# A change to a kernel

A Trainium2 kernel in raw Bass. Each change is traced through the code before it is run; then its result is given, and at the end why.

## The inputs

From the reference program:

~~~python
D_MODEL = 1024
BATCH = 1
SEQ = 512
DEPTH = 1
PLE_DIM = 256
ATTN_HEADS = 8
ATTN_HEAD_DIM = 64
ATTN_WIDTH = ATTN_HEADS * ATTN_HEAD_DIM
Q_BLOCK = 128
CONV_WIDTH = ATTN_WIDTH
CONV_K = 3
N_BRANCH = 2
PEER_HEADS = 8
PEER_NKEYS = 128
PEER_N_EXPERTS = PEER_NKEYS * PEER_NKEYS
PEER_QDIM = 256
PEER_HALF = PEER_QDIM // 2
PEER_TOPK = 16
TOKEN_CHUNK = 128
EPS = 1e-6
IN_SIZES = [ATTN_WIDTH, ATTN_WIDTH, ATTN_WIDTH, ATTN_HEADS,
            CONV_WIDTH, CONV_WIDTH, CONV_WIDTH, D_MODEL, D_MODEL]
IN_TOTAL = sum(IN_SIZES)
IN_SPLITS = np.cumsum(IN_SIZES)[:-1].tolist()
kernel_name = "fox_shortconv_peer_hybrid"
_drawn_inputs = setup_inputs
def setup_inputs(seed: int = 0) -> dict:
    key = jax.random.key(seed)
    ks = jax.random.split(key, 20)
    D = D_MODEL
    f32 = jnp.float32
    nrm = lambda k, shape, s: jax.random.normal(k, shape, f32) * s
    return {
        "x": nrm(ks[0], (BATCH, SEQ, D), 1.0),
        "p": nrm(ks[1], (DEPTH, BATCH, SEQ, PLE_DIM), 1.0),
        "g_mix": 1.0 + nrm(ks[2], (DEPTH, D), 0.02),
        "w_in": nrm(ks[3], (DEPTH, D, IN_TOTAL), D ** -0.5),
        "b_f": jax.random.uniform(ks[4], (DEPTH, ATTN_HEADS), f32, 1.0, 6.0),
        "conv_w": nrm(ks[5], (DEPTH, CONV_K, CONV_WIDTH), CONV_K ** -0.5),
        "w_branch": nrm(ks[6], (DEPTH, N_BRANCH, ATTN_WIDTH, D), ATTN_WIDTH ** -0.5),
        "w_out": nrm(ks[7], (DEPTH, D, D), D ** -0.5),
        "g_ffn": 1.0 + nrm(ks[8], (DEPTH, D), 0.02),
        "w_peer_q": nrm(ks[9], (DEPTH, D, PEER_HEADS, PEER_QDIM), D ** -0.5),
        "peer_k1": nrm(ks[10], (DEPTH, PEER_HEADS, PEER_NKEYS, PEER_HALF), PEER_HALF ** -0.5),
        "peer_k2": nrm(ks[11], (DEPTH, PEER_HEADS, PEER_NKEYS, PEER_HALF), PEER_HALF ** -0.5),
        "peer_u": nrm(ks[12], (DEPTH, PEER_N_EXPERTS, D), D ** -0.5),
        "peer_v": nrm(ks[13], (DEPTH, PEER_N_EXPERTS, D), PEER_HEADS ** -0.5),
        "g_ple": 1.0 + nrm(ks[14], (DEPTH, D), 0.02),
        "w_ple_gate": nrm(ks[15], (DEPTH, D, D), D ** -0.5),
        "w_ple_proj": nrm(ks[16], (DEPTH, PLE_DIM, D), PLE_DIM ** -0.5),
        "g_final": 1.0 + nrm(ks[17], (D,), 0.02),
    }
def setup_inputs(seed=0):
    import zlib
    import numpy as np
    out = dict(_drawn_inputs(seed))
    spreads = {}
    factors = {'g_ple': 42.925, 'g_final': 8.249}
    for name, (base, spread) in spreads.items():
        noise = np.random.default_rng([zlib.crc32(name.encode()), seed]).standard_normal(out[name].shape)
        drawn = base * np.exp(spread * noise) if base else spread * noise
        out[name] = __import__('jax').numpy.asarray(drawn.astype(out[name].dtype))
    for name, factor in factors.items():
        out[name] = (out[name] * factor).astype(out[name].dtype)
    return out
~~~

## The kernel

This version passes the check below. Parts that the changes do not touch are left out, as marked.

~~~python
from contextlib import ExitStack
import concourse.bass as bass
from concourse import mybir
F32 = mybir.dt.float32
F32R = mybir.dt.float32r
BF16 = mybir.dt.bfloat16
U32 = mybir.dt.uint32
ALU = mybir.AluOpType
ACT = mybir.ActivationFunctionType
AX = mybir.AxisListType
P = 128
T = 512
TT = T // P
D = 1024
DC = D // P
HEADS = 8
PAIRS = HEADS // 2
HD = 64
# ... lines 19 to 21 left out
PH = 8
NK = 128
TOPK = 16
HK = PH * TOPK
EPS = 1e-6
MASKED = -3.0e38
UW = 1024
# ... lines 29 to 34 left out
U_PQ = U_OUT + DC
N_PQ = 2 * PH
U_DENSE = U_PQ + N_PQ
# ... lines 38 to 59 stand in the diff
for _i in range(PAIRS):
    MIX += ["C", "x"] + (["q", "k"] if _i < PAIRS - 1 else []) + ["B"]
# ... lines 62 to 69 left out
GT = 32
CH = T // GT
QUAD = 4
QUADS = DENSE // QUAD
CHUNKS = DENSE // GT
HOTS = 4
HOTS = 4
def quad_chunks(q):
    gated = (NK - ROUTE_U - TAIL_U) * DC
    return [ROUTE_U * DC + gated * min(k, QUADS) // QUADS for k in (q, q + 1)]
def units_ended(q):
    a, b = quad_chunks(q)
    return range(a // DC, b // DC)
# ... lines 83 to 96 stand in the diff
CHOSEN_AT = (9, 15, 21)
def peer_block_kernel(nc, xT, pT, stream, w_f, b_f, conv_w, gains, keysT, gate_dram, gelu_dram, outT):
    ctx = ExitStack()
    with ctx:
        def sb(name, shape, dt, where=ctx):
            return where.enter_context(nc.sbuf_tensor(name, shape, dt))
        score_dram = nc.dram_tensor("score_dram", (NK, P, T), F32, kind="Internal").ap()
# ... lines 104 to 111 stand in the diff
        ones = sb("ones", [P, P], F32)
        mean_w = sb("mean_w", [P, 1], F32)
        eps = sb("eps", [P, 1], F32)
        factor = sb("factor", [P, TT], F32)
        ident = sb("ident", [P, P], F32)
        iota_nk = sb("iota_nk", [P, NK], F32)
        iota_k = sb("iota_k", [P, TOPK], BF16)
        gain = sb("gain", [P, 4, DC], F32)
# ... lines 120 to 159 left out
        mix.close()
        gout = sb("gout", [P, 4, T], F32)
        sq1 = gout[:, 0:2, :]
        hf1 = gout[:, 2:4, :]
        score_at = sb("score_at", [P, HK], U32)
        row_at = sb("row_at", [P, HK], U32)
        pick_g = sb("pick_g", [P, HK], F32)
        picked = sb("picked", [P, HK], F32)
        pick_w = sb("pick_w", [P, HK], F32)
        rt = ExitStack()
        i1T = sb("i1T", [P, DENSE], F32, rt)
        i2T = sb("i2T", [P, DENSE], F32, rt)
        gT = sb("gT", [P, DENSE], F32, rt)
        gT_h = sb("gT_h", [P, DENSE], F32R, rt)
        gT_l = sb("gT_l", [P, DENSE], F32R, rt)
        rs = ExitStack()
# ... lines 176 to 190 left out
        gs = ExitStack()
# ... lines 192 to 194 left out
        gs.close()
        rt.close()
# ... lines 197 to 225 stand in the diff
        unit_used = sem("unit_used")
# ... lines 227 to 236 left out
        h_ready = sem("h_ready")
# ... lines 238 to 277 left out
        quad_out = sem("quad_out")
        stage_out = [sem(f"stage_out{i}") for i in range(2)]
        score_kept = [sem(f"score_kept{i}") for i in range(4)]
        early_done = sem("early_done")
        low_own = sem("low_own")
        picks_in = [sem(f"picks_in{i}") for i in range(BATCHES)]
        rows_in = [sem(f"rows_in{i}") for i in range(ROWS)]
        pick_ready = sem("pick_ready")
# ... lines 286 to 294 stand in the diff
        wcopy = sem("wcopy")
        rows_ready = sem("rows_ready")
# ... lines 297 to 308 stand in the diff
            return sum(k in "qkC" for k in MIX[:m])
# ... lines 310 to 316 left out
        def wait_low(eng, n):
            if low_by_dve(n):
                eng.wait_ge(low_own, lows_before(n + 1, True))
            else:
                eng.wait_ge(lo_done, lows_before(n + 1, False))
        @block.sync
        def _(sp):
            for i in range(4):
                sp.dma_start(x[:, 2 * i:2 * i + 2, :], xT[2 * i:2 * i + 2].rearrange("c p t -> p c t")).then_inc(x_in[i], 16)
            def load_gates(g):
                if g >= GATE_BUFS:
                    sp.wait_ge(w_done, GB * (g - GATE_BUFS + 1))
                elif g == 0:
                    for par in range(2):
                        sp.wait_ge(stage_out[par], 16 * (CHUNKS // 2))
                blocks = slice(GB * g, GB * (g + 1))
                sp.dma_start(gate[:, g % GATE_BUFS],
                             gate_dram[CH - CHUNKS:, :, blocks, :].rearrange("c b a t -> b c a t")).then_inc(gate_in[g % GATE_BUFS], 16)
            def load_scores(h):
                if h >= SCORE_BUFS:
                    sp.wait_ge(gelu_done, SC * (h - SCORE_BUFS + 1))
                for b in range(SC * h, SC * (h + 1)):
                    sp.wait_ge(score_kept[b % 4], 16 * (b // 4 + 1))
                sp.dma_start(score_in[:, h % SCORE_BUFS],
                             score_dram[SC * h:SC * (h + 1), :, P:].rearrange("a b t -> b a t")).then_inc(score_back[h % SCORE_BUFS], 16)
            for n in range(N_UNITS):
                m = n - U_V0
                if m in (-3, 2):
# ... lines 345 to 366 stand in the diff
            nc.gpsimd.memset(ones[:], 1.0).then_inc(consts, 1)
            nc.gpsimd.memset(eps[:], EPS).then_inc(consts, 1)
            nc.gpsimd.memset(ident[:], 0.0).then_inc(consts, 1)
# ... lines 370 to 384 left out
            def low(n):
                if low_by_dve(n):
                    return
                pool.wait_ge(hi_done, n + 1)
                nc.gpsimd.tensor_tensor(wl[:, n % SL, :], raw[:, n % RAW, :], wh[:, n % SL, :].bitcast(F32),
                                        ALU.subtract).then_inc(lo_done, 1)
# ... lines 391 to 405 left out
            for n in range(U_DENSE + NK - TAIL_U + SL, U_V0 + SL):
                low(n)
            score_list = score_dram.rearrange("u e t -> (u e t)").unsqueeze(1)
            row_list = stream.rearrange("n p w -> (n p) w")
            def pick(k):
                nc.gpsimd.indirect_dma_start(picked[:, k:k + 1], None, score_list,
                                             bass.IndirectOffsetOnAxis(ap=score_at[:, k:k + 1], axis=0)).then_inc(picks_in[k // BATCH], 16)
# ... lines 413 to 421 stand in the diff
                pool.wait_ge(score_kept[i], 16 * (NK // 4))
            for k in range(BATCH):
                pick(k)
            for step in range(NK):
                if U_V0 + SL + step < N_UNITS:
                    low(U_V0 + SL + step)
# ... lines 428 to 434 left out
        def _(pe):
            def three(out, ah, al, bh, bl, start, stop):
                nc.tensor.matmul(out, ah, bh, start=start, stop=False)
                nc.tensor.matmul(out, ah, bl, start=False, stop=False)
                return nc.tensor.matmul(out, al, bh, start=False, stop=stop)
            def w(part, n, c):
                return part[:, n % SL, c * P:(c + 1) * P]
            def project(n, bank, c0=0, c1=DC):
                for c in range(c0, c1):
                    if c == 0:
                        wait_low(pe, n)
                    last = three(psum[bank][:], w(wh, n, c), w(wl, n, c), hh[:, c, :], hl[:, c, :], c == 0, c == DC - 1)
                if c1 == DC:
                    last.then_inc(unit_used, 1)
                return last
            def project_pair(n, bank, chunks_ready, before):
                wait_low(pe, n + 1)
                for c in range(DC):
                    pe.wait_ge(chunks_ready, before + c + 1)
                    for k in range(2):
                        last = three(psum[bank + k][:], w(wh, n + k, c), w(wl, n + k, c), hh[:, c, :], hl[:, c, :],
                                     c == 0, c == DC - 1)
                        if c == DC - 1:
                            last.then_inc(unit_used, 1)
            def norm_sums(k):
# ... lines 460 to 463 left out
                for tt in range(TT):
                    cols = slice(tt * P, (tt + 1) * P)
# ... lines 466 to 590 left out
            def score_chunk(u, c, which):
                if c == 0 and which == 0:
                    if u < 2:
                        pe.wait_ge(pq_out, N_PQ)
# ... lines 595 to 602 stand in the diff
            def chosen_transposed(r):
                tt = TILE_ORDER[r]
                for k in range(3):
                    pe.wait_ge(chosen_ready, 3 * r + k + 1)
                    nc.tensor.transpose(psum[4 + k][:, tt * P:(tt + 1) * P], chosen[:, r % 2, k, :], ident[:]).then_inc(chT_ready, 1)
# ... lines 608 to 615 left out
            def token_gates(q, k):
                bank = psum[2 + 2 * (q % 3) + k // 2]
# ... lines 618 to 622 left out
            for q in range(QUADS):
                if q >= 3:
                    pe.wait_ge(quad_out, q - 2)
                pe.wait_ge(hot_ready, q + 1)
                first, last = quad_chunks(q)
                for n in range(3 * (last - first)):
# ... lines 629 to 682 stand in the diff
                act.dma_start(dst[:], src).then_inc(const_in, 16)
            def high(n):
                act.wait_ge(raw_in[n % RAW], 16 * (n // RAW + 1))
                nc.scalar.activation(wh[:, n % SL, :], raw[:, n % RAW, :], ACT.Copy).then_inc(hi_done, 1)
            def next_high(n):
                if n + SL < N_UNITS:
                    act.wait_ge(unit_used, n + 1)
                    high(n + SL)
            def square(k, sqb, c):
                if c >= 2:
                    act.wait_ge(sq_used, DC * k + c - 1)
                nc.scalar.activation(sqb[:, c % 2, :], x[:, c, :], ACT.Square).then_inc(sq_ready, 1)
            def root(k):
                act.wait_ge(sum_ready, k + 1)
                nc.scalar.activation(factor[:], psum[6][:, 0:TT], ACT.Sqrt, bias=eps[:]).then_inc(std_ready, 1)
            def norm(k, hfb, highs=()):
                root(k)
                for c in range(DC):
                    act.wait_ge(hf_ready, DC * k + c + 1)
                    nc.scalar.activation(hh[:, c, :], hfb[:, c % 2, :], ACT.Copy).then_inc(hh_ready, 1)
                    for after, n in highs:
                        if after == c:
                            high(n)
# ... lines 706 to 848 left out
            for q in range(QUADS):
                chunk, k = divmod(q, GT // QUAD)
                act.wait_ge(quad_done, q + 1)
                if k == 0 and chunk >= 2:
                    act.wait_ge(stage_out[chunk % 2], 16 * (chunk // 2))
                for half in range(2):
                    parts = psum[2 + 2 * (q % 3) + half][:].rearrange("p (t s a) -> p t s a", t=2, s=2)
                    at = QUAD * k + 2 * half
                    out = nc.scalar.activation(stage[:, chunk % 2, :, at:at + 2].rearrange("p a t -> p t a"),
                                               parts[:, :, 0, :], ACT.Copy)
                out.then_inc(high_out, 1)
                for u in units_ended(q):
                    scores_out(u)
# ... lines 862 to 927 stand in the diff
            def mark(ins):
                chain[0] += 1
                ins.then_inc(dve_own, 1)
            def link(ins):
                mark(ins)
                dve.wait_ge(dve_own, chain[0])
            def add_square(k, sqb, c):
                dve.wait_ge(sq_ready, DC * k + c + 1)
                if c == 0:
                    nc.vector.tensor_copy(rstd[:], sqb[:, 0, :]).then_inc(sq_used, 1)
                else:
                    dve.wait_ge(sq_used, DC * k + c)
                    nc.vector.tensor_tensor(rstd[:], rstd[:], sqb[:, c % 2, :], ALU.add).then_inc(sq_used, 1)
            def norm(k, hfb):
# ... lines 942 to 1117 left out
            def one_hots(q):
                at = slice(QUAD * q, QUAD * (q + 1))
# ... lines 1120 to 1126 left out
                nc.vector.tensor_tensor(hot1[:, q % HOTS, :, 0, :], equal.bitcast(F32),
                                        gT_h[:, at].bitcast(F32).unsqueeze(2).to_broadcast([P, QUAD, NK]),
                                        ALU.mult).then_inc(high_ready, 1)
            for q in range(HOTS):
                one_hots(q)
            for q in range(QUADS):
# ... lines 1133 to 1137 left out
                for half in range(2):
                    parts = psum[2 + 2 * (q % 3) + half][:].rearrange("p (t s a) -> p t s a", t=2, s=2)
                    at = QUAD * k + 2 * half
# ... lines 1141 to 1146 stand in the diff
                dve.wait_ge(gelu_done, b + 1)
# ... lines 1148 to 1227 stand in the diff
        return w.reshape(k // P, P, n // P, P).transpose(2, 1, 0, 3).reshape(n // P, P, -1)
    q, k, v, _, B, C, xc, ga, gc = np.split(w_in, np.cumsum([CW, CW, CW, HEADS, CW, CW, CW, D]), axis=1)
    vt = v.reshape(4, 2, P, CW).transpose(0, 2, 1, 3).reshape(4, P, UW)
    parts = {n: tiles(a) for n, a in (("q", q), ("k", k), ("C", C), ("x", xc), ("B", B))}
    at = dict.fromkeys(parts, 0)
# ... lines 1233 to 1238 left out
    for dc in range(DC):
# ... lines 1240 to 1251 left out
    emb = w_ple_proj.reshape(2, P, 2, 4, P).transpose(2, 1, 3, 0, 4).reshape(2, P, UW)
    for half in range(2):
# ... lines 1254 to 1277 left out
    outT = nc.dram_tensor("outT", (DC, P, T), F32, kind="ExternalOutput").ap()
# ... lines 1279 to 1281 left out
~~~

## The check

Each version is built for the chip and then run in the instruction-level simulator with its race detector on. The run must end, and the outputs must be finite and agree with the reference within bounds. A version can fail by a data race, a semaphore race, a deadlock, NaN or inf, wrong values, a read of memory that it has not written, or a refusal by the build. The simulator fills memory that was never written with NaN and refuses most reads of bytes that still belong to an earlier tile. The race detector takes semaphore waits and drains, with what follows from them, as order. Queue order serves between TensorE's matmuls and transposes, except in the row-tile case below; on another engine it does not order a compute instruction's write after an earlier compute instruction's read, whatever the distance. It also counts as data races, when nothing orders them, two engines on one PSUM bank and 32-partition quadrant, reads included; two matmuls from different row tiles of one tiling mode into one bank and quadrant; and two Pool instructions in which different Q7 cores both read or both write the same 16 partitions, the cores being counted from each operand's start partition. A wait on an engine's compute instruction covers its earlier compute instructions. Most reads of SBUF or PSUM bytes last written under another tensor's name are refused, padding included.

## Change 1, to the kernel above

~~~diff
--- before.py
+++ after.py
@@ -38,22 +38,25 @@
 GB = 8
 GROUPS = NK // GB
 EARLY = GROUPS - 1
-HB = 4
 DENSE = T - P
 GATE_BUFS = 2
-SC = 2
-SCORE_BUFS = 3
+SC = 1
+SCORE_BUFS = 6
+LOW_LAG = 2
 ROUTE_U = 32
 TAIL_U = 18
-GELU_BANKS = 3
-OUT_BANKS = 3
+LAST = 4
+RING = 8
 TILE_ORDER = (1, 2, 3, 0)
 BATCH = 16
 BATCHES = HK // BATCH
-ROWS = 4
+ROWS = 8
+ROW_LAG = 5
 U_V0 = U_DENSE + NK
 U_PLE = U_DENSE + 2 * NK
-N_UNITS = U_PLE + DC + 2
+U_GATE = U_PLE + 3
+N_UNITS = U_GATE + DC
+END_ORDER = (1, 2, 0, 3)
 RAW = 4
 SL = 8
 MIX = ["q", "k"]
@@ -83,14 +86,11 @@
 def picks_at(step):
     return [k for k in range(BATCH, HK) if (k - BATCH) * 7 // 8 == step]
 def rows_at(step):
-    return [k for k in range(HK) if 1 + k * 7 // 8 == step]
+    return [k for k in range(HK) if 2 + k * 7 // 8 == step]
 def batch_at(step):
-    return [b for b in range(BATCHES) if 2 + BATCH * 7 // 8 * b == step]
-COPY_STEP = 117
-TURN_STEP = 119
-ADD_STEP = 120
+    return [b for b in range(BATCHES) if 5 + BATCH * 7 // 8 * b == step]
 def low_by_dve(n):
-    return U_V0 + SL <= n < U_PLE and n % 3 == 0
+    return U_V0 + SL <= n < U_PLE and n % 3 != 0
 def lows_before(n, by_dve):
     return sum(low_by_dve(k) == by_dve for k in range(n))
 EXP_AT = (7, 13, 18, 23)
@@ -104,8 +104,11 @@
         def sem(name):
             return ctx.enter_context(nc.semaphore(name))
         x = sb("x", [P, DC, T], F32)
-        hh = sb("hh", [P, DC, T], F32R)
-        hl = sb("hl", [P, DC, T], F32R)
+        tokens = ExitStack()
+        hh = sb("hh", [P, DC, T], F32R, tokens)
+        hl = sb("hl", [P, DC, T], F32R, tokens)
+        tokens.close()
+        rows = sb("rows", [P, ROWS, D], F32)
         raw = sb("raw", [P, RAW, UW], F32)
         wh = sb("wh", [P, SL, UW], F32R)
         wl = sb("wl", [P, SL, UW], F32R)
@@ -197,29 +200,32 @@
         ex = ExitStack()
         gate = sb("gate", [P, GATE_BUFS, CHUNKS, GB, GT], F32, ex)
         score_in = sb("score_in", [P, SCORE_BUFS, SC, DENSE], F32, ex)
-        act_h = [sb("act_h", [P, GB, DENSE], F32R, ex), hh[:, :, 0:DENSE]]
-        act_l = [sb("act_l", [P, GB, DENSE], F32R, ex), hl[:, :, 0:DENSE]]
-        rows_ex = sb("rows_ex", [P, 2, D], F32, ex)
-        vrow = [gout[:, 0:2, :].rearrange("p a t -> p (a t)"), gout[:, 2:4, :].rearrange("p a t -> p (a t)"),
-                rows_ex[:, 0, :], rows_ex[:, 1, :]]
+        act_h = sb("act_h", [P, RING, DENSE], F32R, ex)
+        act_l = sb("act_l", [P, RING, DENSE], F32R, ex)
+        sparse_sum = sb("sparse_sum", [P, D], F32, ex)
+        scaled = sb("scaled", [P, TT, P], F32, ex)
         ex.close()
         pl = ExitStack()
-        sq2 = sb("sq2", [P, 2, T], F32, pl)
         hf2 = sb("hf2", [P, 2, T], F32, pl)
-        pt = sb("pt", [P, 2, T], F32, pl)
-        pt_h = sb("pt_h", [P, 2, T], F32R, pl)
-        pt_l = sb("pt_l", [P, 2, T], F32R, pl)
         sg = sb("sg", [P, 2, T], F32, pl)
         upd = sb("upd", [P, 2, T], F32, pl)
-        outb = sb("outb", [P, DC, T], F32, pl)
+        emb1 = sb("emb1", [P, TT, T], F32, pl)
+        squares = sb("squares", [P, D], F32, pl)
+        outb = sb("outb", [P, 4, T], F32, pl)
         pl.close()
-        psum = [ctx.enter_context(nc.psum_tensor(f"bank{b}", [P, T], F32)) for b in range(6)]
-        picked_sum = ctx.enter_context(nc.psum_tensor("bank67", [P, D], F32))
-        psum += [picked_sum[:, 0:T], picked_sum[:, T:D]]
+        emb = [gout, emb1]
+        ssq2 = sb("ssq2", [P, TT], F32)
+        std2 = sb("std2", [P, TT], F32)
+        ssq3 = sb("ssq3", [P, 2, TT], F32)
+        bias3 = sb("bias3", [P, TT], F32)
+        std3 = sb("std3", [P, TT], F32)
+        spare = sb("spare", [P, 1], F32)
+        xt = [sparse_sum[:]] + [x[:, 2 * t:2 * t + 2, :].rearrange("p a t -> p (a t)") for t in range(1, TT)]
+        pairs = [ctx.enter_context(nc.psum_tensor(f"pair{b}", [P, D], F32)) for b in range(4)]
+        psum = [pairs[b // 2][:, b % 2 * T:(b % 2 + 1) * T] for b in range(8)]
         x_in = [sem(f"x_in{i}") for i in range(4)]
         const_in = sem("const_in")
         keys_in = sem("keys_in")
-        p_in = sem("p_in")
         raw_in = [sem(f"raw_in{i}") for i in range(RAW)]
         hi_done = sem("hi_done")
         lo_done = sem("lo_done")
@@ -286,9 +292,28 @@
         pick_gelu = sem("pick_gelu")
         pick_weight = sem("pick_weight")
         row_added = sem("row_added")
+        x_turned = sem("x_turned")
         sum_copied = sem("sum_copied")
-        sum_turned = sem("sum_turned")
-        o_ready = sem("o_ready")
+        v_done = sem("v_done")
+        x_copied = sem("x_copied")
+        squared2 = sem("squared2")
+        std2_ready = sem("std2_ready")
+        diag2_ready = sem("diag2_ready")
+        turned2 = sem("turned2")
+        hf2_ready = sem("hf2_ready")
+        hh2_ready = sem("hh2_ready")
+        hl2_ready = sem("hl2_ready")
+        emb_ready = sem("emb_ready")
+        emb_out = sem("emb_out")
+        gate_ready = sem("gate_ready")
+        sg_ready = sem("sg_ready")
+        upd_ready = sem("upd_ready")
+        x3_ready = sem("x3_ready")
+        squared3 = sem("squared3")
+        bias_ready = sem("bias_ready")
+        std3_ready = sem("std3_ready")
+        diag3_ready = sem("diag3_ready")
+        turned3 = sem("turned3")
         score_back = [sem(f"score_back{i}") for i in range(SCORE_BUFS)]
         gate_in = [sem(f"gate_in{i}") for i in range(GATE_BUFS)]
         gelu_done = sem("gelu_done")
@@ -297,12 +322,8 @@
         wf_split = sem("wf_split")
         w_done = sem("w_done")
         wsplit = sem("wsplit")
-        o_out = sem("o_out")
-        pp_split = sem("pp_split")
-        ple_sig = sem("ple_sig")
-        ple_out = sem("ple_out")
         out_ready = sem("out_ready")
-        stored = sem("stored")
+        stored = [sem(f"stored{i}") for i in range(4)]
         dve_own = sem("dve_own")
         block = ctx.enter_context(nc.Block())
         def by_act(m):
@@ -345,22 +366,30 @@
                     load_gates((m + 3) // 5)
                 if 8 < m < NK and m % GB == GB - 4 and m // GB + 1 < GROUPS:
                     load_gates(m // GB + 1)
-                if -2 <= m < NK - 2 and m % SC == 0:
-                    load_scores((m + 2) // SC)
+                if -3 <= m < NK - 3:
+                    load_scores(m + 3)
                 if n >= RAW:
                     wait_low(sp, n - RAW)
-                if U_V0 <= n < U_PLE:
-                    g, dp, hb = m // GB, m % GB // 2, m % 2
-                    first = U_V0 + GB * g + HB * hb
-                    part = stream[first:first + HB, :, 2 * P * dp:2 * P * (dp + 1)]
-                    sp.dma_start(raw[:, n % RAW, :].rearrange("p (j d) -> p j d", j=HB),
-                                 part.rearrange("j p d -> p j d")).then_inc(raw_in[n % RAW], 16)
+                if n == U_PLE:
+                    sp.dma_start(raw[:, n % RAW, :].rearrange("p (k t) -> p k t", k=2), pT).then_inc(raw_in[n % RAW], 16)
+                elif U_PLE < n < U_GATE:
+                    sp.dma_start(raw[:, n % RAW, :], stream[U_PLE + 5 * (n - U_PLE - 1)]).then_inc(raw_in[n % RAW], 16)
+                elif n >= U_GATE:
+                    half, kk = divmod(n - U_GATE, 4)
+                    first = U_PLE + 5 * half + 1
+                    part = stream[first:first + 4, :, 2 * P * kk:2 * P * (kk + 1)]
+                    sp.dma_start(raw[:, n % RAW, :].rearrange("p (j w) -> p j w", j=4),
+                                 part.rearrange("j p w -> p j w")).then_inc(raw_in[n % RAW], 16)
                 else:
                     sp.dma_start(raw[:, n % RAW, :], stream[n]).then_inc(raw_in[n % RAW], 16)
-            for c in range(DC):
-                sp.wait_ge(out_ready, c + 1)
-                sp.dma_start(outT[c], outb[:, c, :]).then_inc(stored, 16)
-            sp.wait_ge(stored, 16 * DC)
+            for i, tile in enumerate(END_ORDER):
+                for half in range(2):
+                    k = 2 * i + half
+                    sp.wait_ge(out_ready, k + 1)
+                    sp.dma_start(outT[4 * half:4 * (half + 1), :, tile * P:(tile + 1) * P].rearrange("c p t -> p c t"),
+                                 outb[:, k % 4, :].rearrange("p (c t) -> p c t", c=4)).then_inc(stored[k % 4], 16)
+            for i in range(4):
+                sp.wait_ge(stored[i], 32)
         @block.gpsimd
         def _(pool):
             nc.gpsimd.memset(mean_w[:], 1.0 / D).then_inc(consts, 1)
@@ -413,9 +442,10 @@
             def fetch_row(k):
                 if k >= ROWS:
                     pool.wait_ge(row_added, k - ROWS + 1)
-                nc.gpsimd.indirect_dma_start(vrow[k % ROWS], None, row_list,
+                nc.gpsimd.indirect_dma_start(rows[:, k % ROWS, :], None, row_list,
                                              bass.IndirectOffsetOnAxis(ap=row_at[:, k:k + 1], axis=0)).then_inc(rows_in[k % ROWS], 16)
             pool.wait_ge(pick_ready, 3)
+            pool.wait_ge(unit_used, U_V0)
             for par in range(2):
                 pool.wait_ge(stage_out[par], 16 * (CHUNKS // 2))
             for i in range(4):
@@ -595,8 +625,8 @@
                     else:
                         pe.wait_ge(early_done, u - 1)
                     wait_low(pe, U_DENSE + u)
-                weights, tokens = ((wh, hh), (wh, hl), (wl, hh))[which]
-                last = nc.tensor.matmul(psum[u % 2][:], w(weights, U_DENSE + u, c), tokens[:, c, :],
+                weights, halves = ((wh, hh), (wh, hl), (wl, hh))[which]
+                last = nc.tensor.matmul(psum[u % 2][:], w(weights, U_DENSE + u, c), halves[:, c, :],
                                         start=c == 0 and which == 0, stop=c == DC - 1 and which == 2)
                 if c == DC - 1 and which == 2:
                     last.then_inc(unit_used, 1)
@@ -629,54 +659,117 @@
                     score_chunk(*divmod(first + n // 3, DC), n % 3)
                     if n % 2 == 1 and n < 2 * QUAD:
                         token_gates(q, n // 2)
+            def turn_x(tile, pair):
+                for c in range(DC):
+                    last = nc.tensor.matmul(pairs[pair][:, c * P:(c + 1) * P], x[:, c, tile * P:(tile + 1) * P], ident[:],
+                                            start=c % 4 == 0, stop=tile == 0 and c % 4 == 3)
+                return last
             for u in range(NK - TAIL_U, NK):
                 for c in range(DC):
                     for which in range(3):
                         score_chunk(u, c, which)
-            pe.wait_ge(quad_out, QUADS)
-            pe.wait_ge(early_done, NK)
-            for p in range(NK):
-                if p == TURN_STEP:
+                if u == NK - TAIL_U + 1:
+                    pe.wait_ge(quad_out, QUADS)
+                    turn_x(0, 2).then_inc(x_turned, 1)
+                    turn_x(1, 1)
+                elif u == NK - TAIL_U + 5:
                     pe.wait_ge(sum_copied, 1)
-                    for dc in range(DC):
-                        last = nc.tensor.transpose(picked_sum[:, dc * P:(dc + 1) * P], vrow[0][:, dc * P:(dc + 1) * P], ident[:])
-                    last.then_inc(sum_turned, 1)
-                g, dp, hb = p // GB, p % GB // 2, p % 2
-                wait_low(pe, U_V0 + p)
+                    turn_x(2, 2)
+            def block_values(b, tile):
+                at = slice((tile - 1) * P, tile * P)
+                for half in range(2):
+                    cols = slice(half * T, (half + 1) * T)
+                    last = three(pairs[tile][:, cols], act_h[:, b % RING, at], act_l[:, b % RING, at],
+                                 wh[:, (U_V0 + b) % SL, cols], wl[:, (U_V0 + b) % SL, cols], False, b == NK - 1)
+                return last
+            for b in range(NK - LAST):
+                wait_low(pe, U_V0 + b)
+                pe.wait_ge(wsplit, b + 1)
+                for tile in range(1, TT):
+                    if b == 0 and tile == TT - 1:
+                        pe.wait_ge(wsplit, RING)
+                        turn_x(tile, tile)
+                    last = block_values(b, tile)
+                last.then_inc(unit_used, 1)
+            def turn_scaled(tile, pair):
+                for c in range(DC):
+                    last = nc.tensor.matmul(pairs[pair][:, c * P:(c + 1) * P], xt[tile][:, c * P:(c + 1) * P], scaled[:, tile, :],
+                                            start=True, stop=True)
+                return last
+            def turn2(i):
+                tile = END_ORDER[i]
+                pe.wait_ge(diag2_ready, tile + 1)
+                if i >= 2:
+                    pe.wait_ge(hf2_ready, 2 * (i - 1))
+                elif i == 0:
+                    pe.wait_ge(wsplit, NK)
+                turn_scaled(tile, i % 2).then_inc(turned2, 1)
+            for tile in range(1, TT):
+                for b in range(NK - LAST, NK):
+                    if tile == 1:
+                        wait_low(pe, U_V0 + b)
+                        pe.wait_ge(wsplit, b + 1)
+                    last = block_values(b, tile)
+                    if tile == TT - 1:
+                        last.then_inc(unit_used, 1)
+                    elif b == NK - 1:
+                        last.then_inc(v_done, 1)
+                if tile > 1:
+                    pe.wait_ge(x_copied, tile - 1)
+                    turn2(tile - 2)
+            pe.wait_ge(row_added, HK)
+            turn2(2)
+            def weights(part, n, parts, k, order):
+                return part[:, n % SL, :].rearrange(order, j=4, k=parts)[:, k]
+            def embedding(half, tile):
+                i = TT * half + tile
+                if i >= 2:
+                    pe.wait_ge(emb_out, i - 1)
+                bank = psum[4 + i % 2].rearrange("p (j w) -> p j w", j=4)
                 for k in range(2):
-                    o = DC * g + 2 * dp + k
-                    if hb == 0 and o >= OUT_BANKS:
-                        pe.wait_ge(o_out, o - OUT_BANKS + 1)
-                    for j in range(HB):
-                        b = GB * g + HB * hb + j
-                        if dp == 0 and k == 0:
-                            pe.wait_ge(wsplit, b + 1)
-                        last = three(psum[o % OUT_BANKS][:, 0:DENSE], w(wh, U_V0 + p, 2 * j + k), w(wl, U_V0 + p, 2 * j + k),
-                                     act_h[g % 2][:, b % GB, :], act_l[g % 2][:, b % GB, :],
-                                     hb == 0 and j == 0, hb == 1 and j == HB - 1)
-                    if k == 0 and hb == 1:
-                        last.then_inc(o_ready, 1)
-                last.then_inc(unit_used, 1)
-            pe.wait_ge(pp_split, 4)
+                    at = slice(k * T + tile * P, k * T + (tile + 1) * P)
+                    n = U_PLE + 1 + half
+                    last = three(bank, wh[:, U_PLE % SL, at], wl[:, U_PLE % SL, at],
+                                 weights(wh, n, 2, k, "p (j k w) -> p k j w"), weights(wl, n, 2, k, "p (j k w) -> p k j w"),
+                                 k == 0, k == 1)
+                last.then_inc(emb_ready, 1)
+            pe.wait_ge(x_copied, 2)
             for half in range(2):
-                emb = U_PLE + 5 * half
-                wait_low(pe, emb)
-                for k4 in range(4):
-                    if half == 1:
-                        pe.wait_ge(ple_out, k4 + 1)
-                    elif k4 == 0:
-                        pe.wait_ge(o_out, DC * GROUPS - 2)
-                    for k in range(2):
-                        last = three(psum[2 + k4][:], w(wh, emb, 2 * k4 + k), w(wl, emb, 2 * k4 + k),
-                                     pt_h[:, k, :], pt_l[:, k, :], k == 0, k == 1)
-                last.then_inc(unit_used, 1)
+                wait_low(pe, U_PLE + 1 + half)
+                for tile in range(TT):
+                    embedding(half, tile)
                 if half == 0:
-                    norm_sums(2)
-                    project_pair(emb + 1, 0, h_ready, 2 * DC)
-                for dc in range(2 if half == 0 else 4, 4 * half + 4):
-                    pe.wait_ge(ple_out, dc - 1)
-                    project(emb + 1 + dc % 4, dc % 2)
-            norm_sums(3)
+                    pe.wait_ge(x_copied, 3)
+                    turn2(3)
+            def ple_gate(half, i):
+                tile, step = END_ORDER[i], TT * half + i
+                cols = slice(tile * P, (tile + 1) * P)
+                if half == 0:
+                    pe.wait_ge(hl2_ready, 2 * (i + 1))
+                if step >= 2:
+                    pe.wait_ge(sg_ready, step - 1)
+                bank = psum[6 + step % 2].rearrange("p (j w) -> p j w", j=4)
+                for c in range(DC):
+                    n = U_GATE + 4 * half + c // 2
+                    if i == 0 and c % 2 == 0:
+                        wait_low(pe, n)
+                    last = three(bank, hh[:, c, cols], hl[:, c, cols],
+                                 weights(wh, n, 2, c % 2, "p (j k w) -> p k j w"), weights(wl, n, 2, c % 2, "p (j k w) -> p k j w"),
+                                 c == 0, c == DC - 1)
+                last.then_inc(gate_ready, 1)
+            def turn3(i):
+                pe.wait_ge(diag3_ready, i + 1)
+                if i >= 2:
+                    pe.wait_ge(out_ready, 2 * (i - 1))
+                turn_scaled(END_ORDER[i], i % 2).then_inc(turned3, 1)
+            for half in range(2):
+                for i in range(TT):
+                    ple_gate(half, i)
+                    if half == 1 and i == 2:
+                        turn3(0)
+                        turn3(1)
+            turn3(2)
+            turn3(3)
         @block.scalar
         def _(act):
             for dst, src in ((gain, gains), (wf, w_f), (bfb, b_f), (convw, conv_w)):
@@ -862,66 +955,116 @@
                 if k == GT // QUAD - 1:
                     act.wait_ge(quad_out, q + 1)
                     act.dma_start(gate_dram[CH - CHUNKS + chunk], stage[:, chunk % 2]).then_inc(stage_out[chunk % 2], 16)
+            def act_bank(b):
+                return psum[6 + b % 2 if b < RING else b % 2][:, 0:DENSE]
             def gelu(b):
                 if b >= NK:
                     return
                 h = b // SC
                 act.wait_ge(score_back[h % SCORE_BUFS], 16 * (h // SCORE_BUFS + 1))
-                if b >= GELU_BANKS:
-                    act.wait_ge(wsplit, b - GELU_BANKS + 1)
-                else:
+                if b == 0:
                     act.wait_ge(quad_out, QUADS)
-                nc.scalar.activation(psum[3 + b % GELU_BANKS][:, 0:DENSE], score_in[:, h % SCORE_BUFS, b % SC, :],
-                                     ACT.Gelu).then_inc(gelu_done, 1)
+                elif b == RING:
+                    act.wait_ge(early_done, NK)
+                elif b % RING >= 2 or b > RING + 1:
+                    act.wait_ge(wsplit, b - 1)
+                nc.scalar.activation(act_bank(b), score_in[:, h % SCORE_BUFS, b % SC, :], ACT.Gelu).then_inc(gelu_done, 1)
             def high_act(b):
                 if b >= NK:
                     return
-                g, j = divmod(b, GB)
                 act.wait_ge(w_done, b + 1)
-                if g == 1 and j == 0:
-                    act.wait_ge(unit_used, U_V0)
-                elif g >= 2 and j == 0:
-                    act.wait_ge(unit_used, U_V0 + GB * (g - 1))
-                nc.scalar.activation(act_h[g % 2][:, j, :], psum[3 + b % GELU_BANKS][:, 0:DENSE], ACT.Copy).then_inc(wcopy, 1)
+                if b >= RING:
+                    act.wait_ge(unit_used, U_V0 + b - RING + 1)
+                nc.scalar.activation(act_h[:, b % RING, :], act_bank(b), ACT.Copy).then_inc(wcopy, 1)
             for u in range(NK - TAIL_U, NK):
                 scores_out(u)
+                if u == NK - TAIL_U + 2:
+                    act.wait_ge(x_turned, 1)
+                    for par in range(2):
+                        act.wait_ge(stage_out[par], 16 * (CHUNKS // 2))
+                    nc.scalar.activation(sparse_sum[:], pairs[2][:], ACT.Copy).then_inc(sum_copied, 1)
                 step = u - NK
-                if step >= -GB:
-                    high_act(step + GB)
-                if step >= -GB - 2:
-                    gelu(step + GB + 2)
+                if step >= -RING:
+                    high_act(step + RING)
+                if -RING - 2 <= step < -2:
+                    gelu(step + RING + 2)
+            gelu(RING)
+            gelu(RING + 1)
             for step in range(NK):
-                high_act(step + GB)
-                gelu(step + GB + 2)
+                high_act(step + RING)
+                gelu(step + RING + 2)
                 for batch in batch_at(step):
                     act.wait_ge(picks_in[batch], 16 * BATCH)
                     part = slice(BATCH * batch, BATCH * (batch + 1))
                     nc.scalar.activation(picked[:, part], picked[:, part], ACT.Gelu).then_inc(pick_gelu, 1)
-                if step == COPY_STEP:
+                if step < NK - RING:
+                    next_high(U_V0 + step)
+            def std_of(tile):
+                if tile == 0:
                     act.wait_ge(row_added, HK)
-                    nc.scalar.activation(vrow[0], picked_sum[:], ACT.Copy).then_inc(sum_copied, 1)
-                if step < NK - GB:
-                    next_high(U_V0 + step)
-            act.wait_ge(w_done, NK)
-            act.dma_start(pt[:], pT).then_inc(p_in, 16)
-            for c in range(DC):
-                next_high(U_PLE - DC + c)
-                act.wait_ge(o_out, DC * (GROUPS - 1) + c + 1)
-                square(2, sq2, c)
-            norm(2, hf2)
-            next_high(U_PLE)
-            next_high(U_PLE + 1)
-            for dc in range(DC):
-                act.wait_ge(unit_used, U_PLE + 5 * (dc // 4) + dc % 4 + 2)
-                if dc >= 2:
-                    act.wait_ge(ple_out, dc - 1)
-                nc.scalar.activation(sg[:, dc % 2, :], psum[dc % 2][:], ACT.Sigmoid).then_inc(ple_sig, 1)
-                if dc >= 1:
-                    act.wait_ge(ple_out, dc)
-                    square(3, sq2, dc - 1)
-            act.wait_ge(ple_out, DC)
-            square(3, sq2, DC - 1)
-            root(3)
+                    nc.scalar.activation(squares[:], xt[0], ACT.Square, accum_out=ssq2[:, 0:1]).then_inc(squared2, 1)
+                else:
+                    if tile == TT - 1:
+                        act.wait_ge(unit_used, U_PLE)
+                    else:
+                        act.wait_ge(v_done, tile)
+                    act.wait_ge(squared2, tile)
+                    nc.scalar.activation(squares[:], pairs[tile][:], ACT.Square, accum_out=ssq2[:, tile:tile + 1]).then_inc(squared2, 1)
+                act.wait_ge(squared2, tile + 1)
+                nc.scalar.activation(std2[:, tile:tile + 1], ssq2[:, tile:tile + 1], ACT.Sqrt, bias=eps[:],
+                                     scale=1.0 / D).then_inc(std2_ready, 1)
+            def high2(i):
+                cols = slice(END_ORDER[i] * P, (END_ORDER[i] + 1) * P)
+                for half in range(2):
+                    act.wait_ge(hf2_ready, 2 * i + half + 1)
+                    nc.scalar.activation(hh[:, 4 * half:4 * (half + 1), cols],
+                                         hf2[:, half, :].rearrange("p (c t) -> p c t", c=4), ACT.Copy).then_inc(hh2_ready, 1)
+            def embeddings(half):
+                for tile in range(TT):
+                    i = TT * half + tile
+                    act.wait_ge(emb_ready, i + 1)
+                    nc.scalar.activation(emb[half][:, tile, :], psum[4 + i % 2], ACT.Copy).then_inc(emb_out, 1)
+            std_of(0)
+            for n in range(U_PLE - SL, U_PLE - LAST):
+                next_high(n)
+            std_of(1)
+            std_of(2)
+            high2(0)
+            std_of(3)
+            for n in range(U_PLE - LAST, U_PLE):
+                next_high(n)
+            high2(1)
+            high2(2)
+            embeddings(0)
+            high2(3)
+            embeddings(1)
+            act.wait_ge(emb_ready, 2 * TT)
+            for n in range(U_PLE, U_GATE):
+                high(n + SL)
+            def std3_of(i):
+                act.wait_ge(squared3, TT + i + 1)
+                nc.scalar.activation(std3[:, i:i + 1], ssq3[:, 1, i:i + 1], ACT.Sqrt, bias=bias3[:, i:i + 1],
+                                     scale=1.0 / D).then_inc(std3_ready, 1)
+            for step in range(2 * TT):
+                half, i = divmod(step, TT)
+                nc.scalar.activation(spare[:], eps[:], ACT.Sigmoid)
+                act.wait_ge(gate_ready, step + 1)
+                if step >= 2:
+                    act.wait_ge(upd_ready, step - 1)
+                nc.scalar.activation(sg[:, step % 2, :], psum[6 + step % 2], ACT.Sigmoid).then_inc(sg_ready, 1)
+                if step == 2 * TT - 1:
+                    nc.scalar.activation(spare[:], eps[:], ACT.Sqrt)
+                act.wait_ge(x3_ready, step + 1)
+                if step >= 1:
+                    act.wait_ge(squared3, step)
+                nc.scalar.activation(squares[:, 0:T], xt[END_ORDER[i]][:, half * T:(half + 1) * T], ACT.Square,
+                                     accum_out=ssq3[:, half, i:i + 1]).then_inc(squared3, 1)
+                if step == TT + 1:
+                    act.wait_ge(bias_ready, 1)
+                    std3_of(0)
+                    std3_of(1)
+                elif step > TT + 1:
+                    std3_of(i)
         @block.vector
         def _(dve):
             chain = [0]
@@ -1141,6 +1284,8 @@
                     sums = stage[:, chunk % 2, :, at:at + 2].rearrange("p a t -> p t a")
                     out = nc.vector.tensor_tensor(sums, parts[:, :, 1, :], sums, ALU.add)
                 out.then_inc(quad_out, 1)
+            def act_bank(b):
+                return psum[6 + b % 2 if b < RING else b % 2][:, 0:DENSE]
             def weigh(b):
                 if b >= NK:
                     return
@@ -1148,80 +1293,114 @@
                 g, j = divmod(b, GB)
                 if j == 0:
                     dve.wait_ge(gate_in[g % GATE_BUFS], 16 * (g // GATE_BUFS + 1))
-                bank = psum[3 + b % GELU_BANKS][:, 0:DENSE].rearrange("p (c t) -> p c t", c=CHUNKS)
+                bank = act_bank(b).rearrange("p (c t) -> p c t", c=CHUNKS)
                 nc.vector.tensor_tensor(bank, bank, gate[:, g % GATE_BUFS, :, j, :], ALU.mult).then_inc(w_done, 1)
             def low_act(b):
                 if b >= NK:
                     return
-                g, j = divmod(b, GB)
                 dve.wait_ge(wcopy, b + 1)
-                nc.vector.tensor_tensor(act_l[g % 2][:, j, :], psum[3 + b % GELU_BANKS][:, 0:DENSE],
-                                        act_h[g % 2][:, j, :].bitcast(F32), ALU.subtract).then_inc(wsplit, 1)
-            def add_values(o):
-                p = GB * (o // DC) + o % DC // 2 * 2 + 1
-                if o % 2 == 0:
-                    dve.wait_ge(o_ready, o // 2 + 1)
-                else:
-                    dve.wait_ge(unit_used, U_V0 + p + 1)
-                nc.vector.tensor_tensor(x[:, o % DC, P:], psum[o % OUT_BANKS][:, 0:DENSE], x[:, o % DC, P:],
-                                        ALU.add).then_inc(o_out, 1)
+                nc.vector.tensor_tensor(act_l[:, b % RING, :], act_bank(b), act_h[:, b % RING, :].bitcast(F32),
+                                        ALU.subtract).then_inc(wsplit, 1)
             def low(n):
                 dve.wait_ge(hi_done, n + 1)
                 nc.vector.tensor_tensor(wl[:, n % SL, :], raw[:, n % RAW, :], wh[:, n % SL, :].bitcast(F32),
                                         ALU.subtract).then_inc(low_own, 1)
             def add_row(k):
                 dve.wait_ge(rows_in[k % ROWS], 16 * (k // ROWS + 1))
-                weight = pick_w[:, k:k + 1]
                 if k == 0:
-                    nc.vector.tensor_scalar(picked_sum[:], vrow[0], weight, None, ALU.mult).then_inc(row_added, 1)
+                    dve.wait_ge(sum_copied, 1)
                 else:
                     dve.wait_ge(row_added, k)
-                    nc.vector.scalar_tensor_tensor(out=picked_sum[:], in0=vrow[k % ROWS], scalar=weight, in1=picked_sum[:],
-                                                   op0=ALU.mult, op1=ALU.add).then_inc(row_added, 1)
+                nc.vector.scalar_tensor_tensor(out=sparse_sum[:], in0=rows[:, k % ROWS, :], scalar=pick_w[:, k:k + 1],
+                                               in1=sparse_sum[:], op0=ALU.mult, op1=ALU.add).then_inc(row_added, 1)
             weigh(0)
-            for b in range(GB):
+            for b in range(RING):
                 weigh(b + 1)
                 low_act(b)
             for step in range(NK):
-                weigh(step + GB + 1)
-                low_act(step + GB)
+                weigh(step + RING + 1)
+                low_act(step + RING)
                 for batch in batch_at(step):
                     dve.wait_ge(pick_gelu, batch + 1)
                     part = slice(BATCH * batch, BATCH * (batch + 1))
                     nc.vector.tensor_tensor(pick_w[:, part], picked[:, part], pick_g[:, part], ALU.mult).then_inc(pick_weight, 1)
-                if step % 2 == 1 and step < NK - GB:
-                    add_values(step - 1)
-                for k in rows_at(step - 2):
+                if step >= LOW_LAG and low_by_dve(U_V0 + SL + step - LOW_LAG):
+                    low(U_V0 + SL + step - LOW_LAG)
+                for k in rows_at(step - ROW_LAG):
                     dve.wait_ge(pick_weight, k // BATCH + 1)
                     add_row(k)
-                if low_by_dve(U_V0 + SL + step):
-                    low(U_V0 + SL + step)
-                if step == ADD_STEP:
-                    dve.wait_ge(sum_turned, 1)
-                    for half in range(2):
-                        part = x[:, 4 * half:4 * (half + 1), 0:P]
-                        link(nc.vector.tensor_tensor(part, psum[6 + half].rearrange("p (c t) -> p c t", c=4), part, ALU.add))
-                if step % 2 == 1 and step < NK - GB:
-                    add_values(step)
-            dve.wait_ge(p_in, 16)
-            for k in range(2):
-                nc.vector.tensor_copy(pt_h[:, k, :], pt[:, k, :]).then_inc(pp_split, 1)
-                dve.wait_ge(pp_split, 2 * k + 1)
-                nc.vector.tensor_tensor(pt_l[:, k, :], pt[:, k, :], pt_h[:, k, :].bitcast(F32), ALU.subtract).then_inc(pp_split, 1)
-            for c in range(DC):
-                add_values(DC * (GROUPS - 1) + c)
-                if c >= 1:
-                    add_square(2, sq2, c - 1)
-            add_square(2, sq2, DC - 1)
-            norm(2, hf2)
-            for dc in range(DC):
-                dve.wait_ge(ple_sig, dc + 1)
-                link(nc.vector.tensor_tensor(upd[:, dc % 2, :], psum[2 + dc % 4][:], sg[:, dc % 2, :], ALU.mult))
-                nc.vector.tensor_tensor(x[:, dc, :], x[:, dc, :], upd[:, dc % 2, :], ALU.add).then_inc(ple_out, 1)
-                if dc >= 1:
-                    add_square(3, sq2, dc - 1)
-            add_square(3, sq2, DC - 1)
-            norm(3, None)
+            def copy_x(tile):
+                if tile == TT - 1:
+                    dve.wait_ge(unit_used, U_PLE)
+                else:
+                    dve.wait_ge(v_done, tile)
+                nc.vector.tensor_copy(xt[tile], pairs[tile][:]).then_inc(x_copied, 1)
+            def scale2(tile):
+                dve.wait_ge(std2_ready, tile + 1)
+                link(nc.vector.reciprocal(std2[:, tile:tile + 1], std2[:, tile:tile + 1]))
+                nc.vector.tensor_scalar(scaled[:, tile, :], ident[:], std2[:, tile:tile + 1], None, ALU.mult).then_inc(diag2_ready, 1)
+            def gained(bank, k, half):
+                return (bank.rearrange("p (c t) -> p c t", c=4),
+                        gain[:, k, 4 * half:4 * (half + 1)].unsqueeze(2).to_broadcast([P, 4, P]))
+            def split2(i):
+                cols = slice(END_ORDER[i] * P, (END_ORDER[i] + 1) * P)
+                dve.wait_ge(turned2, i + 1)
+                for half in range(2):
+                    if i >= 1:
+                        dve.wait_ge(hl2_ready, 2 * (i - 1) + half + 1)
+                    bank, g = gained(psum[2 * (i % 2) + half], 2, half)
+                    nc.vector.tensor_tensor(hf2[:, half, :].rearrange("p (c t) -> p c t", c=4), bank, g, ALU.mult).then_inc(hf2_ready, 1)
+                for half in range(2):
+                    dve.wait_ge(hh2_ready, 2 * i + half + 1)
+                    high = hh[:, 4 * half:4 * (half + 1), cols].bitcast(F32)
+                    nc.vector.tensor_tensor(hl[:, 4 * half:4 * (half + 1), cols], hf2[:, half, :].rearrange("p (c t) -> p c t", c=4),
+                                            high, ALU.subtract).then_inc(hl2_ready, 1)
+            scale2(0)
+            copy_x(1)
+            scale2(1)
+            copy_x(2)
+            scale2(2)
+            split2(0)
+            copy_x(3)
+            scale2(3)
+            for i in range(1, TT):
+                split2(i)
+            def scale3(i):
+                dve.wait_ge(std3_ready, i + 1)
+                link(nc.vector.reciprocal(std3[:, i:i + 1], std3[:, i:i + 1]))
+                nc.vector.tensor_scalar(scaled[:, END_ORDER[i], :], ident[:], std3[:, i:i + 1], None, ALU.mult).then_inc(diag3_ready, 1)
+            def out(i):
+                dve.wait_ge(turned3, i + 1)
+                for half in range(2):
+                    k = 2 * i + half
+                    if k >= 4:
+                        dve.wait_ge(stored[k % 4], 16)
+                    bank, g = gained(psum[2 * (i % 2) + half], 3, half)
+                    nc.vector.tensor_tensor(outb[:, k % 4, :].rearrange("p (c t) -> p c t", c=4), bank, g, ALU.mult).then_inc(out_ready, 1)
+            for step in range(2 * TT):
+                half, i = divmod(step, TT)
+                tile = END_ORDER[i]
+                dve.wait_ge(sg_ready, step + 1)
+                dve.wait_ge(emb_out, 2 * TT)
+                if step >= 2:
+                    dve.wait_ge(x3_ready, step - 1)
+                nc.vector.tensor_tensor(upd[:, step % 2, :], sg[:, step % 2, :], emb[half][:, tile, :], ALU.mult).then_inc(upd_ready, 1)
+                dve.wait_ge(upd_ready, step + 1)
+                part = xt[tile][:, half * T:(half + 1) * T]
+                nc.vector.tensor_tensor(part, part, upd[:, step % 2, :], ALU.add).then_inc(x3_ready, 1)
+                if step == TT - 1:
+                    dve.wait_ge(squared3, TT)
+                    nc.vector.tensor_scalar(bias3[:], ssq3[:, 0, :], 1.0 / D, EPS, ALU.mult, ALU.add).then_inc(bias_ready, 1)
+                elif step == TT + 1:
+                    scale3(0)
+                    scale3(1)
+                elif step == TT + 2:
+                    out(0)
+                    scale3(2)
+                    out(1)
+            scale3(3)
+            out(2)
+            out(3)
 def weight_stream(np, w_in, w_branch, w_out, w_peer_q, peer_u, peer_v, w_ple_gate, w_ple_proj):
     def tiles(w):
         k, n = w.shape
~~~

### Trace

1. Inventory.
- Constants: SC=1, SCORE_BUFS=6, LOW_LAG=2, RING=8, LAST=4, ROWS=8, U_GATE=U_PLE+3, N_UNITS=U_PLE+11, END_ORDER=(1,2,0,3). `rows_at` and `batch_at` are shifted and `low_by_dve` is inverted.
- SBUF: `hh`/`hl` are closed early, so `rows` takes their bytes. `act_h`/`act_l` become rings. New are `sparse_sum`, `scaled`, `emb1`, `squares`, a smaller `outb`, six small tensors from `ssq2` to `spare`, and `xt` over `sparse_sum` and `x`.
- PSUM: four `pairs` of two banks, with `psum` sliced from them.
- Semaphores: `x_turned` to `turned3` added, PLE ones removed, `stored` split in four.
- sync: scores loaded at m+3, values as plain `stream[n]`, pT and the PLE weights through `raw`, stores per token tile.
- gpsimd: rows go to `rows` after `unit_used` U_V0.
- PE: `turn_x`, `block_values`, `turn2`, `embedding`, `ple_gate`, `turn3`.
- ACT: `act_bank`, `std_of`, `high2`, `embeddings`, `std3_of`.
- DVE: `copy_x`, `scale2`, `split2`, `scale3`, `out`; rows are summed in SBUF.

2. Score buffers. `load_scores(m + 3)` gives h=0 at m=-3 and h=127 at m=124. h=6 waits `gelu_done` 1, then h=7 waits 2, so slot h%6 is free each time. At m=-3 `load_gates(0)` comes first and waits for both `stage_out`, which protects the aliased region. Nothing is wrong here.

3. Activation banks. b<8 uses banks 6/7, later b uses 0/1. b=0 waits `quad_out`. b=2 waits `wsplit` 1, b=8 waits `early_done` NK, b=9 follows it on the same engine, and b=10 waits `wsplit` 9, so block 8 has left bank 0. `weigh(b)` is followed by `high_act` through `w_done`, and `low_act` waits `wcopy`. ACT and DVE alternate on each bank under a semaphore.

4. Could the start of this ring deadlock? ACT issues gelu(0) and gelu(1) at steps -10 and -9, then high_act(0) and gelu(2), which needs `wsplit` 1. DVE does weigh(0), weigh(1), low_act(0), all supplied. The wait in weigh(8) is met by gelu(8), issued after the last `scores_out`. PE block 0 waits `wsplit` RING before `turn_x(3, 3)`, and low_act(7) needs nothing of PE after its last score matmul. At step 0, high_act(8) waits `unit_used` U_V0+1, which block 0 gives. The cycle does not close.

5. `turn_x` and accumulation. The start at c=0 and c=4 clears one bank's bits; c=1..3 find them clear and overwrite. `block_values` then runs with start False onto those bits, so the turned x is added to. Pair 2 first holds tile 0 and is reused only after `sum_copied`. Pair 3 waits `wsplit` 8. `turn_scaled` starts every group, but its groups are single matmuls on disjoint columns; as the PSUM page of the Trainium skill says, bits are cleared, not data. The values hold.

6. `rows` against `hh`/`hl`. Both old tensors are 16 KiB per partition and `rows` is 8*1024*4 = 32 KiB. Pool waits `unit_used` U_V0, so the last score matmul has read `hh`. The new `hh` writes follow `hf2_ready`, hence `turned2`. The first `diag2_ready` comes from `std_of(0)`, which waits `row_added` HK. Every `hh`/`hl` column is rewritten before `hl2_ready` releases PE. Names and order both agree.

7. Values and weights. A value block multiplies `act_h` [experts, tokens] with `wh` [experts, 512 columns] into [tokens, columns], a legal 512-column bank. `stream[U_PLE + 5 * (n - U_PLE - 1)]` reads U_PLE and U_PLE+5; the host's transpose gives (j k w), as `weights` expects. Gate unit half 0, kk=3 reads columns 768:1024 of four units, so chunks 6 and 7. Slots: eight gate units fill all eight slots, and the last three highs wait `emb_ready` 8. The pool tail that issues their lows is left out.

8. Row lag. Row 8 is fetched at pool step 2+7=9 and needs `row_added` 1, made at DVE step 2+5=7. Row 127 is added at step 118, right after weigh(127). So `squares`, inside the old `gate` bytes, is written after the last gate read because `std_of(0)` waits `row_added` HK.

9. The tail, where both ACT and DVE take x from PSUM. PE ends tile 1 at b=NK-1 with `v_done` 1. DVE runs `scale2(0)`, then `copy_x(1)`:
`dve.wait_ge(v_done, tile)` and `tensor_copy(xt[tile], pairs[tile][:])`.
ACT runs `std_of(0)`, four `next_high`, then `std_of(1)`:
`act.wait_ge(v_done, tile)`, `act.wait_ge(squared2, tile)`, and a Square reading `pairs[tile][:]`.
Is anything between the two reads of banks 2 and 3? `squared2` is raised by ACT alone, so `squared2` 1 orders ACT after its own tile 0. `copy_x(1)` never waits `squared2` or `std2_ready` 2; the only earlier ACT wait on DVE's path is `std2_ready` 1, about tile 0. ACT never waits `x_copied`; only PE does. The two reads are therefore unordered, on all four quadrants of both banks.

10. Does another wait close it from either side? On ACT, `next_high` waits `unit_used` U_PLE-4, a PE count from before tile 1's last blocks. On DVE, `scale2(1)` waits `std2_ready` 2, but only after `copy_x(1)` has issued. Tile 2 is alike: `copy_x(2)` follows `std2_ready` 2, while `std_of(2)` supplies 3. Tile 3: both wait `unit_used` U_PLE; `split2(0)` before `copy_x(3)` waits `hh2_ready` from `high2(0)`, which precedes `std_of(3)` on ACT. Three pairs stay open. The Trainium skill's PSUM page lists ScalarE-read with VectorE-read in one bank and quadrant as a collision, and the check counts reads too.

11. The other tail uses. `turn2(1)` writes pair 1 after `x_copied` 2 and `diag2_ready` 3, so both readers of tile 1 are done. Pair 0 waits `wsplit` NK. Banks 4/5 for `embedding` wait `x_copied` 2, and `turn2(1)`'s `diag2_ready` 3 covers ACT's read. Banks 6/7 for gates follow `hl2_ready`; tile 3 was copied by then and its square precedes `high2(1)`. `sg`, `upd` and `outb` slots each wait their consumer. `copy_x` overwrites x chunks that PE finished reading long before.

12. Weighing. Indices, rings and deadlock chains hold in the printed lines. The one fault is the unordered pair of reads of `pairs[1]` (then 2 and 3) by ACT's Square and DVE's copy. Both are released by the same `v_done`, so no schedule supplies an order. The values would be right; the expected report is a data race on a PSUM bank.

Verdict before the run: it fails with a data race (chance of passing: 6 in 100).

### Result

The version failed with a data race.

~~~text
PsumBankConflict: PSUM bank conflict (core 0): Activation READ(pair1) and the earlier DVE READ(pair1) both use PSUM bank 2, partitions 0-31, and nothing orders them: the earlier instruction is DVE instruction #1799 and engine Activation is only synchronized with DVE instructions through #1796.
Prior Instruction I-19004 : DVE TensorCopy wait:S[v_done]>=1 out=[dt.float32@x_set+1024:[[4096, 128], [1, 1024]]] in=[dt.float32@pair1_set:[[1024, 128], [1, 1024]]]  update:S[x_copied]++1
Current Instruction I-15251 : ACT Activation wait:S[squared2]>=1 out=[dt.float32@squares_set:[[1024, 128], [1, 1024]], dt.float32@ssq2_set+1:[[4, 128], [1, 1]]] in=[dt.float32@pair1_set:[[1024, 128], [1, 1024]], 0, 1, 0] func=ActivationFunctionType.Square  update:S[squared2]++1
~~~

## Trying a fix

Steps 9 and 10 found this fault: DVE #1799 is `copy_x(1)` reading `pair1`, the ACT instruction is `std_of(1)`'s Square, and ACT knows DVE only through #1796. Tiles 2 and 3 need the same order. The patch also orders the last two writes of `spare` on ACT, which no wait separates.

~~~diff
--- before.py
+++ after.py
@@ -1005,8 +1005,5 @@
                     nc.scalar.activation(squares[:], xt[0], ACT.Square, accum_out=ssq2[:, 0:1]).then_inc(squared2, 1)
                 else:
-                    if tile == TT - 1:
-                        act.wait_ge(unit_used, U_PLE)
-                    else:
-                        act.wait_ge(v_done, tile)
+                    act.wait_ge(x_copied, tile)
                     act.wait_ge(squared2, tile)
                     nc.scalar.activation(squares[:], pairs[tile][:], ACT.Square, accum_out=ssq2[:, tile:tile + 1]).then_inc(squared2, 1)
@@ -1054,4 +1051,5 @@
                 nc.scalar.activation(sg[:, step % 2, :], psum[6 + step % 2], ACT.Sigmoid).then_inc(sg_ready, 1)
                 if step == 2 * TT - 1:
+                    act.wait_ge(sg_ready, step + 1)
                     nc.scalar.activation(spare[:], eps[:], ACT.Sqrt)
                 act.wait_ge(x3_ready, step + 1)
~~~

`x_copied` at `tile` means that DVE has finished reading that pair, and it carries DVE's earlier wait on `v_done` or `unit_used`. No cycle arises: `copy_x(1)`, `copy_x(2)` and `copy_x(3)` need only earlier results of ACT, and `high2(0)` precedes `std_of(3)`. PE reuses the pairs after `diag2_ready`, which covers the Squares. The added `sg_ready` wait is on an instruction already issued. The risk is a later fault in the tail that the first report hid. Chance of passing: 77 in 100.

The patched version failed with a data race.

~~~text
RaceCondition: Single-core race (core 0)
WRITE(hf2) without proper synchronization with prior op READ(std2) which is DVE instruction #1804, but this WRITE is only synchronized with DVE instructions through #1803.
Prior Instruction I-19015 : DVE TensorScalarPtr wait:S[dve_own]>=646 out=[dt.float32@scaled_set+256:[[512, 128], [1, 128]]] in=[dt.float32@ident_set:[[128, 128], [1, 128]], dt.float32@std2_set+2:[[4, 128], [1, 1]]] op0=AluOpType.mult reverse0=False op1=AluOpType.bypass reverse1=False apply_transpose=False is_tensor_scalar_addr=False is_scalar_tensor_tensor=False is_tensor_tensor_scan=False negate_second_output=False  update:S[diag2_ready]++1
[cut]
~~~

### A second try, on top of the first

The bank conflict is gone; a fault it hid now shows. The prior instruction, DVE #1804, is `scale2(2)` reading `std2`; the current text is cut, but WRITE(hf2) must be the first multiply of `split2(0)`, synchronized only through #1803. Two names collide because change 1 allocates `ssq2` to `spare` after `pl.close()`, so they take the bytes where `hf2` begins. A wait alone would not serve: `std_of(3)` puts its sum and root there while `hf2` holds tile 1, and `split2` overwrites `std2`. The seven small tensors need bytes of their own beside `hf2`. Allocating them in `pl`, after `outb`, gives that for all seven and leaves the space total unchanged: `pl` grows slightly past 32 KiB, under the 63 KiB of `ex`.

~~~diff
--- before.py
+++ after.py
@@ -213,12 +213,12 @@
         squares = sb("squares", [P, D], F32, pl)
         outb = sb("outb", [P, 4, T], F32, pl)
+        ssq2 = sb("ssq2", [P, TT], F32, pl)
+        std2 = sb("std2", [P, TT], F32, pl)
+        ssq3 = sb("ssq3", [P, 2, TT], F32, pl)
+        bias3 = sb("bias3", [P, TT], F32, pl)
+        std3 = sb("std3", [P, TT], F32, pl)
+        spare = sb("spare", [P, 1], F32, pl)
         pl.close()
         emb = [gout, emb1]
-        ssq2 = sb("ssq2", [P, TT], F32)
-        std2 = sb("std2", [P, TT], F32)
-        ssq3 = sb("ssq3", [P, 2, TT], F32)
-        bias3 = sb("bias3", [P, TT], F32)
-        std3 = sb("std3", [P, TT], F32)
-        spare = sb("spare", [P, 1], F32)
         xt = [sparse_sum[:]] + [x[:, 2 * t:2 * t + 2, :].rearrange("p a t -> p (a t)") for t in range(1, TT)]
         pairs = [ctx.enter_context(nc.psum_tensor(f"pair{b}", [P, D], F32)) for b in range(4)]
~~~

The small tensors now lie behind `outb`, over the last slot of `score_in` and short of `sparse_sum` and `scaled`, which stay live. Their first write is in `std_of(0)`, after `row_added` HK; DVE had by then passed `weigh(127)`, hence the last gelu. No live name overlaps them, and the peak of space stays as it was. What remains is a possible third fault later in the tail, in the gates or the final norm. Chance of passing: 77 in 100.

The patched version passed the check.

The pass confirms both cures in the simulator; the version was not run on a chip. ACT's Square gives up its overlap with the copy. The `sg_ready` wait may be more order than needed: no run tested it alone. Try 2 miscounts "seven": they are six. Its first reason for "A wait alone would not serve" is false: `x_copied` 3 already put `std_of(3)` after `split2(0)`. DVE waits on `diag2_ready` 3 and 4 before its first two `split2` would order `std2`, but not ACT's first write of `spare`, whose bytes `split2(3)` still reads as `hf2`; that needs an ACT wait on `hl2_ready` 7 as well. Moving the tensors removes both hazards.

## Why change 1 failed

The deciding rule is in the check and in the Trainium skill's PSUM page: two engines on one bank and quadrant need an order, even for two reads. Before the change DVE alone read the value sums, in `add_values`, so no second reader had to be ordered.

The second fault has another rule: tensors that share bytes share their hazards, and on DVE queue order does not put a write after an earlier read. DVE's read of `std2` in `scale2(2)` raises `diag2_ready`, and nothing on DVE waits for that count before `split2(0)` writes the bytes as `hf2`. The kernel before the change had nothing allocated after `pl.close()` in SBUF.

A chip is exposed to the first fault too: the page measured ScalarE-read with VectorE-read raising `PSUM_COLLISION`, with wrong data, when the accesses overlap. This kernel on a chip: not run.

The trace in hindsight. The forecast was right, by the real cause; steps 9 and 10 decided it.

Step 11 gives a false ground in "Banks 6/7 for gates follow `hl2_ready`; tile 3 was copied by then": the first gate waits `hl2_ready` 2, which comes from `split2(0)`, before `copy_x(3)`. What it concludes holds, because PE has passed `turn2(3)`, which waits `x_copied` 3 and `diag2_ready` 4.

Step 12 is false in "The one fault": `ssq2` and `std2` are allocated after `pl.close()` and share bytes with `hf2`, as the first try's run showed. As the change stood, `std_of(3)` also wrote there with no wait on `split2(0)` reading `hf2`; the patched version's wait for `x_copied` 3 orders that pair. ACT's first write of `spare`, before its first `gate_ready` wait, was likewise unordered with `split2(3)` reading `hf2`, until the second try moved it. Step 12's "Both are released by the same `v_done`" does not hold for tile 3, where both engines wait `unit_used` U_PLE, as step 10 says.

Step 7 left the pool tail open as unprinted.

To carry over. When a change lets two engines read one PSUM bank and 32-partition quadrant, look for a chain of waits from one read to the other, through a third engine if need be; a shared producer count orders neither. Also check what a tensor allocated after a closed stack shares bytes with.
